# A change to a kernel

A Trainium2 kernel in Tile. Each change is traced through the code before it is run; then its result is given, and at the end why.

## The inputs

From the reference program:

~~~python
D_MODEL = 2048
BATCH = 1
SEQ = 256
DEPTH = 1
ATT_HEADS = 8
ATT_KV_HEADS = 2
HEAD_DIM = 128
IDX_HEADS = 8
IDX_DIM = 64
TOPK_MAX = 256
Q_BLOCK = 128
ROPE_THETA = 10000.0
ATT_SCALE = HEAD_DIM ** -0.5
IDX_SCALE = (IDX_HEADS * IDX_DIM) ** -0.5
HG_HEADS = 8
HG_KEY_DIM = 128
HG_VAL_DIM = 128
HG_CHUNK = 64
N_GROUPS = 4
EXPERTS_PER_GROUP = 8
N_EXPERTS = N_GROUPS * EXPERTS_PER_GROUP
EXPERT_FF = D_MODEL // 4
EPS = 1e-6
IN_SPLITS = (ATT_HEADS * HEAD_DIM, ATT_KV_HEADS * HEAD_DIM, ATT_KV_HEADS * HEAD_DIM,
             IDX_HEADS * IDX_DIM, IDX_DIM, IDX_HEADS,
             HG_HEADS * HG_KEY_DIM, HG_HEADS * HG_KEY_DIM, HG_HEADS * HG_VAL_DIM, HG_HEADS * HG_VAL_DIM,
             D_MODEL, D_MODEL)
IN_WIDTH = sum(IN_SPLITS)
kernel_name = 'hybrid_dsa_hgrn2_hmoe_block'
_first_inputs = setup_inputs
_narrow_inputs = setup_inputs
~~~

The reference program's inputs, by name, type and shape:

~~~text
x: float32 [1, 256, 2048]
c: float32 [1, 2048]
positions: int32 [1, 256]
w_ada: float32 [1, 2048, 12288]
b_ada: float32 [1, 12288]
g_norm1: float32 [1, 2048]
w_in: float32 [1, 2048, 10312]
g_head: float32 [1, 8, 128]
hg_lower_bounds: float32 [2, 1024]
w_attn_up: float32 [1, 1024, 2048]
w_hgrn_up: float32 [1, 1024, 2048]
w_out: float32 [1, 2048, 2048]
g_norm2: float32 [1, 2048]
w_router_group: float32 [1, 2048, 4]
b_router_group: float32 [1, 4]
w_router_expert: float32 [1, 2048, 32]
b_router_expert: float32 [1, 32]
w_exp_gate: float32 [1, 32, 2048, 512]
w_exp_up: float32 [1, 32, 2048, 512]
w_exp_down: float32 [1, 32, 512, 2048]
g_final: float32 [2048]
~~~

## The kernel

This version passes the check below. Parts that the changes do not touch are left out, as marked.

~~~python
from contextlib import ExitStack
import numpy as np
import concourse.bass as bass
from concourse import mybir
F32 = mybir.dt.float32
F32R = mybir.dt.float32r
I32 = mybir.dt.int32
AF = mybir.ActivationFunctionType
OP = mybir.AluOpType
AX = mybir.AxisListType
PSUM = bass.MemoryType.PSUM
D = 2048
S = 256
KT = D // 128
EPS = 1e-6
ATT_SCALE = 128 ** -0.5
IDX_SCALE = 512 ** -0.5
TOPK = 64
NEG = -1.0e30
LOWEST = -3.0e38
TAKEN = -3.3e38
C_HQ, C_HF, C_HI, C_HOG, C_GA, C_GH = 2120, 3144, 4168, 5192, 6216, 8264
N_EXP, CAP, FF = 32, 64, 512
R2 = 6
def _two_pi():
    parts, rest = [], 2 * np.pi
    for _ in range(2):
        m, e = np.frexp(rest)
        p = float(np.ldexp(np.floor(m * 4096), e - 12))
        parts.append(p)
        rest -= p
    return parts + [float(np.float32(rest))]
TWO_PI = _two_pi()
K_ID, K_IOTA, K_KEEP = 0, 128, 192
K_U, K_V, K_SU, K_NC, K_INV, K_CH, K_N = 192, 320, 448, 576, 704, 800, 802
def constants():
    k = np.zeros((128, K_N), np.float32)
    i = np.arange(128)
    same = (i[:, None] // 64) == (i[None, :] // 64)
    k[:, K_ID:K_ID + 128] = np.eye(128)
    k[:, K_U:K_U + 128] = same & (i[:, None] <= i[None, :])
    k[:, K_V:K_V + 128] = same & (i[:, None] > i[None, :])
    k[:, K_SU:K_SU + 128] = i[:, None] < i[None, :]
    k[:, K_NC:K_NC + 128] = i[None, :] > i[:, None]
    for c0, dim in ((K_INV, 128), (K_INV + 64, 64)):
        k[:, c0:c0 + dim // 2] = np.power(np.float32(10000.0), -np.arange(0, dim, 2, dtype=np.float32) / np.float32(dim))
    k[:, K_IOTA:K_IOTA + 64] = np.arange(64)
    k[:, K_CH] = i < 64
    k[:, K_CH + 1] = i >= 64
    return k
class Block:
    def __init__(self, nc, tc, a, tap=None):
        self.nc, self.tc, self.a = nc, tc, a
        self.tap = tap or (lambda name, ap: None)
        with ExitStack() as ctx:
            self.ctx = ctx
            self.cst = ctx.enter_context(tc.tile_pool(name="cst", bufs=1))
            self.big = ctx.enter_context(tc.tile_pool(name="big", bufs=1))
            self.psum = ctx.enter_context(tc.tile_pool(name="ps", bufs=1, space=PSUM))
            self.n = 0
            self.sec = "a"
            with tc.tile_pool(name="dense", bufs=1, reuse_waits="tile") as self.dn:
                self.prepare()
                self.router_weights()
                self.first_columns()
                self.side = [self.attention(), self.hgrn()]
                self.middle_columns()
                self.merge()
                self.project()
            with tc.tile_pool(name="moe", bufs=1, reuse_waits="tile") as self.moe:
                self.experts()
    def name(self, s):
        self.n += 1
        return f"{self.sec}_{s}{self.n}"
    def t8(self, shape, dt=F32):
        return self.big.tile(shape, dt, name=self.name("t8"), tag="t8", bufs=8)
    def t2(self, shape, dt=F32, tag="t2"):
        return self.dn.tile(shape, dt, name=self.name("t2"), tag=tag, bufs=25)
    def t1(self, shape, dt=F32):
        return self.dn.tile(shape, dt, name=self.name("t1"), tag="t1", bufs=6)
    def sm(self, shape, dt=F32):
        n = int(np.prod(shape[1:]))
        return self.dn.tile(shape, dt, name=self.name("sm"), tag="sm" if n <= 32 else "smm", bufs=40 if n <= 32 else 8)
    def keep(self, shape, dt=F32):
        return self.cst.tile(shape, dt, name=self.name("c"))
    def keepd(self, shape, dt=F32):
        return self.dn.tile(shape, dt, name=self.name("d"))
    def step(self, n=1):
        sec = self.sec
        for _ in range(n):
            while self.side:
                try:
                    next(self.side[0])
                    break
                except StopIteration:
                    self.side.pop(0)
        self.sec = sec
    def acc(self):
        return self.psum.tile([128, 512], F32, name=self.name("acc"), tag="acc", bufs=4)
    def misc(self):
        return self.psum.tile([128, 512], F32, name=self.name("ps"), tag="misc", bufs=3)
    def adabank(self):
        return self.psum.tile([128, 512], F32, name=self.name("ada"), tag="ada", bufs=1)
    def unit(self, src, shape):
        t = self.big.tile(shape, F32, name=self.name("u"), tag="ring", bufs=4)
        self.nc.sync.dma_start(t, src)
        return t
    def rsqrt(self, v, n):
        nc = self.nc
        sh = self.sm([128, 32], I32)
        nc.vector.tensor_scalar(sh[:, :n], v.bitcast(I32), 1, None, op0=OP.logical_shift_right)
        yi = self.sm([128, 32], I32)
        nc.vector.tensor_scalar(yi[:, :n], sh[:, :n], -1.0, float(0x5F3759DF), op0=OP.mult, op1=OP.add)
        y = yi.bitcast(F32)[:, :n]
        t = self.sm([128, 32])
        for _ in range(3):
            if n <= 2:
                for i in range(n):
                    nc.vector.scalar_tensor_tensor(t[:, i:i + 1], y[:, i:i + 1], v[:, i:i + 1], y[:, i:i + 1],
                                                   op0=OP.mult, op1=OP.mult)
            else:
                nc.vector.tensor_mul(t[:, :n], y, y)
                nc.vector.tensor_mul(t[:, :n], t[:, :n], v)
            nc.vector.tensor_scalar(t[:, :n], t[:, :n], -0.5, 1.5, op0=OP.mult, op1=OP.add)
            nc.vector.tensor_mul(y, y, t[:, :n])
        return y
    def mean_eps(self, ss, n):
        v = self.sm([128, 32])
        self.nc.vector.tensor_scalar(v[:, :ss.shape[-1]], ss, 1.0 / n, EPS, op0=OP.mult, op1=OP.add)
        return v[:, :ss.shape[-1]]
    def split_psum(self, ps, hi, lo, scale=1.0):
        nc = self.nc
        nc.scalar.activation(hi, ps, AF.Copy, scale=scale)
        if scale == 1.0:
            nc.vector.tensor_sub(lo, ps, hi.bitcast(F32))
        else:
            nc.vector.scalar_tensor_tensor(lo, ps, scale, hi.bitcast(F32), op0=OP.mult, op1=OP.subtract)
    def split_w(self, raw, n):
        nc = self.nc
        hi = self.dn.tile([128, 2, n], F32R, name=self.name("wr"), tag="wr", bufs=3)
        lo = self.dn.tile([128, 2, n], F32R, name=self.name("wl"), tag="wl", bufs=3)
        nc.scalar.activation(hi, raw, AF.Copy)
        nc.vector.tensor_sub(lo, raw, hi.bitcast(F32))
        return hi, lo
    def product(self, src, nk, c0, n, left, ps):
        nc = self.nc
        v = src.rearrange("(j p) c -> p j c", p=128)
        for u in range(nk // 4):
            raw = self.unit(v[:, 4 * u:4 * u + 4, c0:c0 + n], [128, 4, n])
            for q in range(2):
                hi, lo = self.split_w(raw[:, 2 * q:2 * q + 2, :], n)
                for jj in range(2):
                    j = 4 * u + 2 * q + jj
                    for t in range(2):
                        lr, ll = left(j, t)
                        self.three(ps[t][:, :n], lr, ll, hi[:, jj, :], lo[:, jj, :], j == 0, j == nk - 1)
            self.next_ada()
            self.step()
    def three(self, out, lr, ll, hi, lo, start, stop):
        mm = self.nc.tensor.matmul
        mm(out, lr, hi, start=start, stop=False)
        mm(out, lr, lo, start=False, stop=False)
        mm(out, ll, hi, start=False, stop=stop)
    def prepare(self):
# ... lines 165 to 169 left out
        crow = self.dn.tile([16, 128], F32, name="crow")
        nc.sync.dma_start(crow, a["c"].rearrange("o (r f) -> (o r) f", f=128))
        nc.sync.dma_start(k, a["consts"][:, 0:K_KEEP])
        rows = self.dn.tile([128, 128], F32, name="rows")
# ... lines 174 to 177 left out
        for t in range(2):
            x = self.t8([128, D])
            (nc.sync, nc.scalar)[t].dma_start(x, a["x"][0, t * 128:(t + 1) * 128, :])
            self.xt.append(x)
        q.dma_start(kd, a["consts"][:, K_KEEP:])
        grow = self.dn.tile([16, 128], F32, name="grow")
# ... lines 184 to 186 left out
        self.U, self.V, self.SU, self.NC = [kd[:, i - K_KEEP:i - K_KEEP + 128] for i in (K_U, K_V, K_SU, K_NC)]
# ... lines 188 to 195 left out
        ps = self.misc()
# ... lines 197 to 202 left out
        self.ca = ca
        self.mod = {n: self.keep([128, 16]) for n in ("sc2", "sh2", "gt1", "gt2")}
        self.ada_i = 0
        cpad = self.keepd([128, 16, 32])
# ... lines 207 to 210 left out
        ps = self.misc()
# ... lines 212 to 216 left out
        nc.vector.tensor_scalar(self.bsc[:, 16:], cols[:, 64:80], 1.0, None, op0=OP.add)
        self.yT = [self.t8([128, 8, 256]) for _ in range(2)]
        s1 = self.sm([128, 2])
        for t in range(2):
# ... lines 221 to 235 left out
        ps = self.misc()
# ... lines 237 to 254 left out
        ps = self.misc()
# ... lines 256 to 259 left out
    def ada_turn(self, ps):
        nc = self.nc
        part = self.t2([128, 512])
        nc.scalar.activation(part, ps, AF.Copy)
        tp = self.misc()
        for i in range(4):
            nc.tensor.transpose(tp[:, i * 128:(i + 1) * 128], part[:, i * 128:(i + 1) * 128], self.ident)
        return tp.rearrange("p (i c r) -> p i c r", i=4, c=4)
    def next_ada(self):
# ... lines 269 to 271 left out
        self.ada_i += 1
        name, base = (("sc2", 64), ("sh2", 48), ("gt1", 32), ("gt2", 80))[part]
        if j == 0:
            self.ada_ps = self.adabank()
# ... lines 276 to 279 left out
        if j == KT - 1:
            v = self.ada_turn(self.ada_ps)
            add = self.bsc[:, 16:32] if name == "sc2" else self.cols[:, base:base + 16]
            out = self.mod[name].rearrange("p (c i) -> p i c", c=4)
            self.nc.vector.tensor_add(out, v[:, :, :, 0], add.rearrange("p (c i) -> p i c", c=4))
    def first_columns(self):
# ... lines 286 to 288 left out
        va = a["w_ada"][0].rearrange("(j p) c -> p j c", p=128)
        self.hr = [self.t8([128, 8, 256], F32R) for _ in range(2)]
        self.hl = [self.t8([128, 8, 256], F32R) for _ in range(2)]
        self.zi = [self.dn.tile([128, 584], F32, name=self.name("zi"), tag="zi", bufs=2) for _ in range(2)]
        cols = [(0, 512), (512, 512), (1024, 512), (1536, 292), (1828, 292), (2120, 512), (2632, 512)]
# ... lines 294 to 310 left out
        for g in range(4):
            ps = bank[g]
            v = self.ada_turn(ps)[:, :, :, 0]
            G = self.sm([128, 4, 2])
# ... lines 315 to 321 left out
            for i in range(4):
# ... lines 323 to 325 left out
                nc.vector.tensor_scalar(h, self.yT[j // 8][:, j % 8, :], G[:, i, 0:1], G[:, i, 1:2], op0=OP.mult, op1=OP.add)
                nc.scalar.activation(hr, h, AF.Copy)
                nc.vector.tensor_sub(hl, h, hr.bitcast(F32))
            for c, (c0, n) in enumerate(cols):
# ... lines 330 to 338 left out
                for t in range(2):
                    if g == 0:
                        if n == 512:
                            z[t][c] = self.t2([128, 512])
                        else:
                            z[t][c] = self.zi[t][:, c0 - 1536:c0 - 1536 + n]
                        nc.scalar.activation(z[t][c], acc[t][:, :n], AF.Copy)
                    else:
                        nc.vector.tensor_add(z[t][c], z[t][c], acc[t][:, :n])
# ... lines 348 to 357 left out
    def left_h(self, j, t):
        s = slice(t * 128, (t + 1) * 128)
        return self.hr[j // 8][:, j % 8, s], self.hl[j // 8][:, j % 8, s]
# ... lines 361 to 400 left out
    def attention(self):
# ... lines 402 to 416 left out
        for t in range(2):
# ... lines 418 to 422 left out
            nc.tensor.transpose(ps[:, :128], ik2, self.ident)
            nc.scalar.activation(ikT[:, t * 128:(t + 1) * 128], ps[:, :128], AF.Copy)
        for t in range(2):
            self.rope(self.ziq[t], 8, 32, t, 64)
# ... lines 427 to 429 left out
            q = self.t2([128, 512])
            nc.scalar.activation(q, ps, AF.Copy)
            iqT.append(q)
            yield
# ... lines 434 to 467 left out
        for t in range(2):
            self.rope(self.zkv[t][:, 0:256], 2, 64, t, 0)
            ps = self.misc()
            for g in range(2):
                nc.tensor.transpose(ps[:, g * 128:(g + 1) * 128], self.zkv[t][:, g * 128:(g + 1) * 128], self.ident)
            nc.scalar.activation(kT[:, :, t * 128:(t + 1) * 128], ps[:, :256].rearrange("p (g s) -> p g s", g=2), AF.Copy)
            yield
            self.sec = "att"
        self.yaT = [self.t8([128, 8, 256], F32R) for _ in range(2)]
        for t in range(2):
            nk = 128 * (t + 1)
            for g in range(2):
# ... lines 480 to 484 left out
                qT = self.t2([128, 512])
                nc.scalar.activation(qT, ps, AF.Copy)
                P = []
                for i2 in range(2):
# ... lines 489 to 495 left out
                    L = self.t2([128, 2, 256])
# ... lines 497 to 511 left out
                for b in range(t + 1):
# ... lines 513 to 515 left out
                    pT = self.t2([128, 512])
                    nc.scalar.activation(pT, ps, AF.Copy)
                    nc.tensor.matmul(out, self.zkv[b][:, 256 + g * 128:256 + (g + 1) * 128], pT, start=b == 0, stop=b == t)
                s = slice(t * 128, (t + 1) * 128)
# ... lines 520 to 524 left out
    def dense_columns(self, c0):
        ps = [self.acc(), self.acc()]
        self.product(self.a["w_in"][0], KT, c0, 512, self.left_h, ps)
        return ps
    def gate2(self, dst, ps, tmp):
        self.nc.scalar.activation(tmp, ps, AF.Tanh, scale=0.5)
        self.nc.vector.scalar_tensor_tensor(dst, tmp, 1.0, ps, op0=OP.add, op1=OP.mult)
    def middle_columns(self):
# ... lines 533 to 537 left out
        for hh in range(2):
            AB = []
            for i in range(2):
                ps = self.misc()
                self.spread(self.lbc[:, 8 * i + 4 * hh:8 * i + 4 * hh + 4], ps)
                x = self.t2([128, 512])
                nc.scalar.activation(x, ps, AF.Copy)
                AB.append(x)
            A, B = AB
# ... lines 547 to 554 left out
            for t in range(2):
                v = self.t2([128, 512])
                nc.scalar.activation(v, ps[t], AF.Copy)
                self.v[t][hh] = v
        self.hog_columns()
# ... lines 560 to 576 left out
    def heads(self, x):
        return x.rearrange("p (h d) -> p h d", d=128)
    def hgrn(self):
# ... lines 580 to 584 left out
        for i in range(2):
            m = self.t2([128, 4, 128])
            nc.gpsimd.memset(m, 0.0)
            attm.append(m)
        self.yhT = [self.t8([128, 8, 256], F32R) for _ in range(2)]
        state = [None, None]
        late = []
        for hh in range(2):
            for t in range(2):
# ... lines 594 to 616 left out
                T = []
                for src in (qd, kd):
                    ps = self.misc()
                    for h in range(4):
                        nc.tensor.transpose(ps[:, h * 128:(h + 1) * 128], src[:, h * 128:(h + 1) * 128], self.ident)
                    d = self.t2([128, 4, 128])
                    nc.scalar.activation(d, self.heads(ps), AF.Copy)
                    T.append(d)
                qdT, kdT = T
                ps = self.misc()
                for h in range(4):
                    mm(ps[:, h * 128:(h + 1) * 128], kdT[:, h, :], qdT[:, h, :], start=True, stop=True)
                am = attm[hh]
                nc.vector.copy_predicated(am, keepm[:, None, :].to_broadcast([128, 4, 128]), self.heads(ps))
                yield
                self.sec = "hgrn"
                o = self.misc()
                for h in range(4):
                    mm(o[:, h * 128:(h + 1) * 128], am[:, h, :], v[:, h * 128:(h + 1) * 128], start=h == 0,
                       stop=False, skip_group_check=True)
                for c in range(2):
                    rows = slice(64 * c, 64 * c + 64)
                    st = state[hh]
                    if st is not None:
                        for h in range(4):
                            mm(o[rows, h * 128:(h + 1) * 128], qdT[:, h, rows], st[:, h, :], start=False, stop=True,
                               skip_group_check=True)
                    if t == 1 and c == 1:
                        break
                    up = self.misc()
                    for h in range(4):
                        mm(up[:, h * 128:(h + 1) * 128], ke[rows, h * 128:(h + 1) * 128], v[rows, h * 128:(h + 1) * 128],
                           start=True, stop=True)
                    new = self.t2([128, 4, 128])
                    if st is None:
                        nc.vector.tensor_copy(new, self.heads(up))
                    else:
                        for h in range(4):
                            nc.vector.scalar_tensor_tensor(new[:, h, :], st[:, h, :], dec[:, h, c:c + 1],
                                                           up[:, h * 128:(h + 1) * 128], op0=OP.mult, op1=OP.add)
                    state[hh] = new
                yield
                self.sec = "hgrn"
                on = self.t2([128, 4, 128])
                nc.scalar.activation(on, self.heads(o), AF.Copy)
                s2 = self.t2([128, 4, 128])
                nc.vector.tensor_mul(s2, on, on)
                ss = self.sm([128, 4])
                nc.vector.tensor_reduce(ss, s2, axis=AX.X, op=OP.add)
                r = self.rsqrt(self.mean_eps(ss, 128), 4)
                late.append((t, hh, on, r))
                yield
        for t, hh, on, r in late:
            while self.og[t][hh] is None:
                yield
            self.sec = "hgo"
            for h in range(4):
                nc.vector.scalar_tensor_tensor(on[:, h, :], on[:, h, :], r[:, h:h + 1],
                                               self.og[t][hh][:, h * 128:(h + 1) * 128], op0=OP.mult, op1=OP.mult)
            ps = self.misc()
            for h in range(4):
                nc.tensor.transpose(ps[:, h * 128:(h + 1) * 128], on[:, h, :], self.ident)
            s = slice(t * 128, (t + 1) * 128)
            self.split_psum(self.heads(ps), self.yhT[0][:, 4 * hh:4 * hh + 4, s], self.yhT[1][:, 4 * hh:4 * hh + 4, s])
            yield
        self.tap("yhT", self.yhT[0].bitcast(F32))
    def spread(self, col, ps):
        nc = self.nc
        dg = self.t2([128, 512])
        for i in range(4):
            nc.vector.tensor_scalar(dg[:, i * 128:(i + 1) * 128], self.ident, col[:, i:i + 1], None, op0=OP.mult)
        nc.tensor.matmul(ps, self.ones, dg, start=True, stop=True)
    def gates(self):
        self.sec = "gate"
        self.sig = [[None] * 8 for _ in range(2)]
        for c in range(8):
            ps = self.dense_columns(C_GA + 512 * c)
            for t in range(2):
                g = self.t2([128, 512])
                self.nc.scalar.activation(g, ps[t], AF.Tanh, scale=0.5)
                self.sig[t][c] = g
    def left_of(self, pair):
        def left(j, t):
            s = slice(t * 128, (t + 1) * 128)
            return pair[0][:, j, s], pair[1][:, j, s]
        return left
    def left_m(self, j, t):
        s = slice(t * 128, (t + 1) * 128)
        return self.mT[j // 8][0][:, j % 8, s], self.mT[j // 8][1][:, j % 8, s]
    def merge(self):
        self.sec = "up"
        nc, a = self.nc, self.a
        self.sec = "up"
        self.mT = [[self.t8([128, 8, 256], F32R) for _ in range(2)] for _ in range(2)]
        for c in range(4):
            for k, (w, left) in enumerate((("w_attn_up", self.yaT), ("w_hgrn_up", self.yhT))):
                ps = [self.acc(), self.acc()]
                self.product(a[w][0], 8, 512 * c, 512, self.left_of(left), ps)
                for t in range(2):
                    m = self.sig[t][4 * k + c]
                    nc.vector.scalar_tensor_tensor(m, m, 1.0, ps[t], op0=OP.add, op1=OP.mult)
            for t in range(2):
                m = self.sig[t][c]
                nc.vector.tensor_add(m, m, self.sig[t][4 + c])
                ps = self.misc()
                for i in range(4):
                    nc.tensor.transpose(ps[:, i * 128:(i + 1) * 128], m[:, i * 128:(i + 1) * 128], self.ident)
                s = slice(t * 128, (t + 1) * 128)
                g, j = c // 2, 4 * (c % 2)
                self.split_psum(self.heads(ps), self.mT[g][0][:, j:j + 4, s], self.mT[g][1][:, j:j + 4, s], scale=0.5)
    def router_weights(self):
        nc, a = self.nc, self.a
        q = nc.gpsimd
        wr = self.keepd([128, KT, 36])
        q.dma_start(wr[:, :, 0:4], a["w_router_group"][0].rearrange("(j p) e -> p j e", p=128))
        q.dma_start(wr[:, :, 4:36], a["w_router_expert"][0].rearrange("(j p) e -> p j e", p=128))
        br = self.keepd([128, 36])
        q.dma_start(br[:, 0:4], a["b_router_group"].to_broadcast([128, 4]))
        q.dma_start(br[:, 4:36], a["b_router_expert"].to_broadcast([128, 32]))
        self.wr, self.br = wr, br
        self.rev = self.keepd([128, 8])
        nc.vector.tensor_scalar(self.rev, self.k[:, K_IOTA:K_IOTA + 8], -1.0, 8.0, op0=OP.mult, op1=OP.add)
    def router_bias(self):
        nc = self.nc
        sh2, G2 = self.mod["sh2"], self.mod["sc2"]
        nc.vector.tensor_mul(G2, G2, self.cols[:, 112:128])
        tr = self.sm([128, 36])
        nc.vector.tensor_scalar(tr, self.wr[:, 0, :], sh2[:, 0:1], None, op0=OP.mult)
        for j in range(1, KT):
            nc.vector.scalar_tensor_tensor(tr, self.wr[:, j, :], sh2[:, j:j + 1], tr, op0=OP.mult, op1=OP.add)
        ps = self.misc()
        nc.tensor.matmul(ps[:, 0:36], self.ones, tr, start=True, stop=True)
        nc.vector.tensor_add(self.br, self.br, ps[:, 0:36])
        nc.vector.tensor_mul(self.wr, self.wr, G2[:, :, None].to_broadcast([128, KT, 36]))
    def project(self):
        self.sec = "out"
        nc, a = self.nc, self.a
        self.router_bias()
        self.x2 = [self.t8([128, D]) for _ in range(2)]
        ss = [self.sm([128, 4]) for _ in range(2)]
        rt = self.misc()
        for c in range(4):
            s = slice(512 * c, 512 * c + 512)
            gp = self.misc()
            self.spread(self.mod["gt1"][:, 4 * c:4 * c + 4], gp)
            gt = self.t2([128, 512])
            nc.scalar.activation(gt, gp, AF.Copy)
            ps = [self.acc(), self.acc()]
            self.product(a["w_out"][0], KT, 512 * c, 512, self.left_m, ps)
            x2 = []
            for t in range(2):
                x = self.t2([128, 512])
                nc.gpsimd.dma_start(x, a["x"][0, t * 128:(t + 1) * 128, s])
                x2.append(self.x2[t][:, s])
                nc.vector.tensor_mul(x2[t], ps[t], gt)
                nc.vector.tensor_add(x2[t], x2[t], x)
                scr = self.t2([128, 512])
                nc.scalar.activation(scr, x2[t], AF.Square, accum_out=ss[t][:, c:c + 1])
            for t in range(2):
                tp = self.misc()
                for i in range(4):
                    nc.tensor.transpose(tp[:, i * 128:(i + 1) * 128], x2[t][:, i * 128:(i + 1) * 128], self.ident)
                xT = self.t2([128, 512])
                if t:
                    nc.vector.tensor_copy(xT, tp)
                else:
                    nc.scalar.activation(xT, tp, AF.Copy)
                for i in range(4):
                    nc.tensor.matmul(rt[:, 64 * t:64 * t + 36], xT[:, i * 128:(i + 1) * 128], self.wr[:, 4 * c + i, :],
                                     start=c == 0 and i == 0 and t == 0, stop=c == 3 and i == 3, skip_group_check=True)
        rstd = self.keep([128, 2])
        v = self.sm([128, 2])
        for t in range(2):
            nc.vector.tensor_reduce(v[:, t:t + 1], ss[t], axis=AX.X, op=OP.add)
        r = self.rsqrt(self.mean_eps(v, D), 2)
        nc.vector.tensor_copy(rstd, r)
        self.rstd = rstd
        self.route(rt)
    def route(self, rt):
        self.sec = "route"
        nc = self.nc
        V = nc.vector
        T = lambda n, m: self.sm([128, n, m])
        g, e = T(2, 4), T(8, 8)
        for t in range(2):
            for out, c0, n in ((e[:, 4 * t:4 * t + 4, :].rearrange("p g e -> p (g e)"), 4, 32), (g[:, t, :], 0, 4)):
                V.scalar_tensor_tensor(out, rt[:, 64 * t + c0:64 * t + c0 + n], self.rstd[:, t:t + 1], self.br[:, c0:c0 + n],
                                       op0=OP.mult, op1=OP.add)
        self.tap("g", g)
        self.tap("e", e)
        def first(v, r, n):
            mx, eq, m = T(r, 1), T(r, n), T(r, 1)
            V.tensor_reduce(mx, v, axis=AX.X, op=OP.max)
            V.tensor_tensor(eq, v, mx.to_broadcast([128, r, n]), op=OP.is_equal)
            V.tensor_mul(eq, eq, self.rev[:, None, 0:n].to_broadcast([128, r, n]))
            V.tensor_reduce(m, eq, axis=AX.X, op=OP.max)
            V.tensor_tensor(eq, eq, m.to_broadcast([128, r, n]), op=OP.is_equal)
            return mx, eq
        m1, o1 = first(e, 8, 8)
        gmax, og = first(g, 2, 4)
        e2 = T(8, 8)
        V.scalar_tensor_tensor(e2, o1, LOWEST, e, op0=OP.mult, op1=OP.add)
        eg = T(2, 4)
        V.tensor_sub(eg, g, gmax.to_broadcast([128, 2, 4]))
        nc.scalar.activation(eg, eg, AF.Exp)
        m2, o2 = first(e2, 8, 8)
        pg = T(2, 1)
        V.tensor_reduce(pg, eg, axis=AX.X, op=OP.add)
        sel = self.keepd([128, 2, 32])
        self.comb = self.keep([128, 2, 32])
        sel8 = sel.rearrange("p t (g e) -> p (t g) e", e=8)
        comb8 = self.comb.rearrange("p t (g e) -> p (t g) e", e=8)
        og1 = og.rearrange("p t g -> p (t g)")[:, :, None].to_broadcast([128, 8, 8])
        V.tensor_add(sel8, o1, o2)
        V.tensor_mul(sel8, sel8, og1)
        ex = T(8, 1)
        V.tensor_sub(ex, m2, m1)
        nc.scalar.activation(ex, ex, AF.Exp)
        den = T(8, 1)
        V.tensor_scalar(den, ex, 1.0, None, op0=OP.add)
        d24 = den.rearrange("p (t g) o -> p t (g o)", t=2)
        V.tensor_mul(d24, d24, pg.to_broadcast([128, 2, 4]))
        V.reciprocal(den, den)
        V.tensor_mul(d24, d24, og)
        V.tensor_mul(comb8, o2, ex.to_broadcast([128, 8, 8]))
        V.tensor_add(comb8, comb8, o1)
        V.tensor_mul(comb8, comb8, den.to_broadcast([128, 8, 8]))
        pos = self.misc()
        su = self.SU
        nc.tensor.matmul(pos[:, 0:32], su, sel[:, 0, :], start=True, stop=True)
        nc.tensor.matmul(pos[:, 32:64], su, sel[:, 1, :], start=False, stop=False, skip_group_check=True)
        nc.tensor.matmul(pos[:, 32:64], self.ones, sel[:, 0, :], start=False, stop=True, skip_group_check=True)
        self.pos = self.keep([128, 2, 32])
        V.scalar_tensor_tensor(self.pos, pos[:, 0:64].rearrange("p (t e) -> p t e", t=2), 1.0, sel, op0=OP.add, op1=OP.mult)
        V.tensor_scalar(self.pos, self.pos, -1.0, None, op0=OP.add)
        self.over = self.keep([128, 2, 32])
        V.tensor_scalar(self.over, self.pos, float(CAP) - 0.5, None, op0=OP.is_gt)
        cnt = self.sm([128, 1])
        V.tensor_reduce(cnt, self.over.rearrange("p t e -> p (t e)"), axis=AX.X, op=OP.add)
        V.tensor_mul(self.over, self.over, self.comb)
        ps = self.misc()
        nc.tensor.matmul(ps[:, 0:1], self.ones, cnt, start=True, stop=True)
        self.flag = self.keep([128, 1], I32)
        V.tensor_copy(self.flag, ps[:, 0:1])
        self.tap("pos", self.pos)
        self.tap("comb", self.comb)
        for t in range(2):
            self.tap(f"x2{t}", self.x2[t])
    def room(self, shape):
        tag, pool = self.ring_order[self.ring_i % len(self.ring_order)]
        self.ring_i += 1
        bufs = {"ring": 4, "t8": 8, "ring2": R2}[tag]
        return pool.tile(shape, F32, name=self.name("u"), tag=tag, bufs=bufs)
    def slot(self, src, shape):
        t = self.room(shape)
        self.nc.sync.dma_start(t, src)
        return t
    def mt(self, shape, tag, bufs):
        return self.moe.tile(shape, F32, name=self.name(tag), tag=tag, bufs=bufs)
    def experts(self):
        self.sec = "moe"
        nc, a = self.nc, self.a
        V = nc.vector
        mm = nc.tensor.matmul
        self.ring_i = 0
        self.ring_order = [("ring", self.big)] * 4 + [("t8", self.big)] * 4 + [("ring2", self.moe)] * R2
        self.z = [self.t8([128, D]) for _ in range(2)]
        gt2 = self.moe.tile([128, D], F32, name="gt2")
        for c in range(4):
            ps = self.rows_of(self.mod["gt2"][:, 4 * c:4 * c + 4])
            V.tensor_copy(gt2[:, 512 * c:512 * c + 512], ps)
        iota = self.k[:, K_IOTA:K_IOTA + CAP]
        wg = a["w_exp_gate"][0].rearrange("e (j p) f -> e p j f", p=128)
        wu = a["w_exp_up"][0].rearrange("e (j p) f -> e p j f", p=128)
        wd = a["w_exp_down"][0].rearrange("e (j p) d -> e p j d", p=128)
        for g4 in range(N_EXP // 4):
            P = []
            for t in range(2):
                p = self.mt([128, 4, CAP], "P", 4)
                for i in range(4):
                    e = 4 * g4 + i
                    V.tensor_scalar(p[:, i, :], iota, self.pos[:, t, e:e + 1], self.rstd[:, t:t + 1], op0=OP.is_equal, op1=OP.mult)
                P.append(p.rearrange("p e s -> p (e s)"))
            xg = []
            if g4:
                self.gather(P, xg, KT)
            for pr in range(2):
                e0 = 4 * g4 + 2 * pr
                gT = []
                for i in range(2):
                    e = e0 + i
                    sl = slice((2 * pr + i) * CAP, (2 * pr + i + 1) * CAP)
                    gu = self.acc()
                    for u in range(4):
                        wgu = [self.slot(w[e, :, 4 * u:4 * u + 4, :], [128, 4, FF]) for w in (wg, wu)]
                        self.gather(P, xg, 4 * u + 4)
                        for jj in range(4):
                            j = 4 * u + jj
                            for k in range(2):
                                mm(gu[64 * k:64 * k + 64, :], xg[j][:, sl], wgu[k][:, jj, :], start=j == 0, stop=j == KT - 1,
                                   skip_group_check=True)
                    gs = self.mt([128, FF], "gu", 2)
                    V.tensor_copy(gs, gu)
                    ps = self.misc()
                    for f in range(4):
                        nc.tensor.transpose(ps[:, f * 128:(f + 1) * 128], gs[:, f * 128:(f + 1) * 128], self.ident)
                    v = ps.rearrange("p (f s) -> p f s", f=4)
                    si = self.mt([128, 4, CAP], "si", 2)
                    nc.scalar.activation(si, v[:, :, 0:CAP], AF.Silu)
                    h = self.mt([128, 4, CAP], "hT", 4)
                    V.tensor_mul(h, si, v[:, :, CAP:2 * CAP])
                    gT.append(h)
                ps = self.misc()
                for t in range(2):
                    p = self.mt([128, 2, CAP], "Pc", 4)
                    for i in range(2):
                        V.tensor_scalar(p[:, i, :], iota, self.pos[:, t, e0 + i:e0 + i + 1], self.comb[:, t, e0 + i:e0 + i + 1],
                                        op0=OP.is_equal, op1=OP.mult)
                    nc.tensor.transpose(ps[:, t * 128:(t + 1) * 128], p.rearrange("p e s -> p (e s)"), self.ident)
                sc = self.mt([128, 256], "S", 2)
                nc.scalar.activation(sc, ps[:, 0:256], AF.Copy)
                if e0 == N_EXP - 2:
                    self.prepare_finish()
                for c in range(4):
                    s = slice(512 * c, 512 * c + 512)
                    wdd = [self.slot(wd[e0 + i, :, :, s], [128, 4, 512]) for i in range(2)]
                    yp = self.acc()
                    for f in range(4):
                        for i in range(2):
                            mm(yp[64 * i:64 * i + 64, :], gT[i][:, f, :], wdd[i][:, f, :], start=f == 0, stop=f == 3,
                               skip_group_check=True)
                    ys = self.mt([128, 512], "ys", 4)
                    V.tensor_mul(ys, yp, gt2[:, s])
                    for t in range(2):
                        ps = self.misc()
                        mm(ps, sc[:, t * 128:(t + 1) * 128], ys, start=True, stop=True)
                        V.tensor_add(self.z[t][:, s], (self.x2 if e0 == 0 else self.z)[t][:, s], ps)
                    if e0 == N_EXP - 2:
                        self.scale_columns(c)
        self.overflow(wg, wu, wd, gt2)
        for t in range(2):
            self.tap(f"z{t}", self.z[t])
        self.finish()
    def overflow(self, wg, wu, wd, gt2):
        nc, tc = self.nc, self.tc
        V = nc.vector
        mm = nc.tensor.matmul
        n = nc.values_load(self.flag[0:1, 0:1], min_val=0, max_val=2 * S)
        with tc.If(n > 0):
            P = []
            for t in range(2):
                p = self.mt([128, 2, 128], "P", 4)
                V.memset(p, 0.0)
                V.tensor_scalar(p[:, t, :], self.ident, self.rstd[:, t:t + 1], None, op0=OP.mult)
                P.append(p.rearrange("p e s -> p (e s)"))
            self.ring_i, self.ring_order = 0, [("ring", self.big)] * 2
            room = [self.room([128, 8, 256]) for _ in range(2)]
            self.ring_i, self.ring_order = 0, [("ring2", self.moe)] * R2
            xg = self.gather(P, [], KT, [room[j // 8][:, j % 8, :] for j in range(KT)])
            with tc.For_i(0, N_EXP, 1) as e:
                pg = [self.acc(), self.acc()]
                pu = [self.acc(), self.acc()]
                one = bass.ds(e, 1)
                for u in range(4):
                    wgu = [self.slot(w[one, :, 4 * u:4 * u + 4, :].rearrange("o p j f -> p (o j) f"), [128, 4, FF]) for w in (wg, wu)]
                    for jj in range(4):
                        j = 4 * u + jj
                        for t in range(2):
                            for k, ps in ((0, pg), (1, pu)):
                                mm(ps[t], xg[j][:, t * 128:(t + 1) * 128], wgu[k][:, jj, :], start=j == 0, stop=j == KT - 1)
                hT = []
                for t in range(2):
                    h = self.mt([128, FF], "ys", 4)
                    nc.scalar.activation(h, pg[t], AF.Silu)
                    V.tensor_mul(h, h, pu[t])
                    ps = self.misc()
                    for f in range(4):
                        nc.tensor.transpose(ps[:, f * 128:(f + 1) * 128], h[:, f * 128:(f + 1) * 128], self.ident)
                    x = self.mt([128, FF], "gu", 2)
                    V.tensor_copy(x, ps)
                    hT.append(x)
                for c in range(4):
                    s = slice(512 * c, 512 * c + 512)
                    w = self.slot(wd[one, :, :, s].rearrange("o p j d -> p (o j) d"), [128, 4, 512])
                    for t in range(2):
                        ps = self.misc()
                        for f in range(4):
                            mm(ps, hT[t][:, f * 128:(f + 1) * 128], w[:, f, :], start=f == 0, stop=f == 3)
                        y = self.mt([128, 512], "ys", 4)
                        V.tensor_mul(y, ps, gt2[:, s])
                        z = self.z[t][:, s]
                        V.scalar_tensor_tensor(z, y, self.over[:, t, one], z, op0=OP.mult, op1=OP.add)
            for c in range(4):
                self.scale_columns(c)
    def gather(self, P, xg, upto, room=None):
        nc = self.nc
        while len(xg) < upto:
            j = len(xg)
            ps = self.misc()
            for t in range(2):
                nc.tensor.matmul(ps[:, 0:256], self.x2[t][:, j * 128:(j + 1) * 128], P[t], start=t == 0, stop=t == 1)
            x = room[j] if room else self.mt([128, 256], "xg", 22)
            nc.scalar.activation(x, ps[:, 0:256], AF.Identity, scale=self.mod["sc2"][:, j:j + 1], bias=self.mod["sh2"][:, j:j + 1])
            xg.append(x)
        return xg
    def rows_of(self, col):
        dg = self.mt([128, 512], "ys", 4)
        for i in range(4):
            self.nc.vector.tensor_scalar(dg[:, i * 128:(i + 1) * 128], self.ident, col[:, i:i + 1], None, op0=OP.mult)
        ps = self.acc()
        self.nc.tensor.matmul(ps, self.ones, dg, start=True, stop=True)
        return ps
    def prepare_finish(self):
        nc = self.nc
        self.zg = [self.t8([128, D]) for _ in range(2)]
        self.ss = [self.mt([128, 4], "ss", 2) for _ in range(2)]
        self.gf = []
        for c in range(4):
            ps = self.rows_of(self.gfin[:, 4 * c:4 * c + 4])
            for i in range(2):
                x = self.mt([128, 256], "xg", 22)
                nc.scalar.activation(x, ps[:, 256 * i:256 * i + 256], AF.Copy)
                self.gf.append(x)
    def scale_columns(self, c):
        nc = self.nc
        for t in range(2):
            z = self.z[t][:, 512 * c:512 * c + 512]
            scr = self.mt([128, 512], "ys", 4)
            nc.scalar.activation(scr, z, AF.Square, accum_out=self.ss[t][:, c:c + 1])
            for i in range(2):
                s = slice(512 * c + 256 * i, 512 * c + 256 * i + 256)
                nc.vector.tensor_mul(self.zg[t][:, s], self.z[t][:, s], self.gf[2 * c + i])
    def finish(self):
        self.sec = "fin"
        nc, a = self.nc, self.a
        V = nc.vector
        v = self.mt([128, 2], "s2", 2)
        for t in range(2):
            V.tensor_reduce(v[:, t:t + 1], self.ss[t], axis=AX.X, op=OP.add)
        self.sm = lambda shape, dt=F32: self.moe.tile(shape, dt, name=self.name("sm"), tag="sm", bufs=8)
        r = self.rsqrt(self.mean_eps(v, D), 2)
        for c in range(4):
            s = slice(512 * c, 512 * c + 512)
            nc.scalar.activation(self.zg[0][:, s], self.zg[0][:, s], AF.Copy, scale=r[:, 0:1])
            V.tensor_scalar(self.zg[1][:, s], self.zg[1][:, s], r[:, 1:2], None, op0=OP.mult)
            for t in range(2):
                nc.sync.dma_start(a["out"][0, t * 128:(t + 1) * 128, s], self.zg[t][:, s])
def body(nc, tc, a, tap=None):
    Block(nc, tc, a, tap)
_INS = ["x", "c", "positions", "w_ada", "b_ada", "g_norm1", "w_in", "g_head", "hg_lower_bounds", "w_attn_up", "w_hgrn_up",
        "w_out", "g_norm2", "w_router_group", "b_router_group", "w_router_expert", "b_router_expert",
        "w_exp_gate", "w_exp_up", "w_exp_down", "g_final"]
def kernel(**inputs):
    import concourse.bacc as bacc
    import concourse.tile as tile
    from concourse.bass_utils import run_bass_kernel_spmd
    nc = bacc.Bacc("TRN2", target_bir_lowering=False, num_devices=1)
    arrays = {n: np.ascontiguousarray(inputs[n]) for n in _INS}
    arrays["consts"] = constants()
    a = {n: nc.dram_tensor(n, v.shape, mybir.dt.from_np(v.dtype), kind="ExternalInput").ap() for n, v in arrays.items()}
    a["out"] = nc.dram_tensor("out", (1, S, D), F32, kind="ExternalOutput").ap()
    with tile.TileContext(nc) as tc:
        body(nc, tc, a)
    r = run_bass_kernel_spmd(nc, [arrays], core_ids=[0])
    return r.results[0]["out"]
~~~

## The check

Each version is built for the chip and then run in the instruction-level simulator with its race detector on. The run must end, and the outputs must be finite and agree with the reference within bounds. A version can fail by a data race, a semaphore race, a deadlock, NaN or inf, wrong values, a read of memory that it has not written, or a refusal by the build. The simulator fills memory that was never written with NaN and refuses most reads of bytes that still belong to an earlier tile. Tile gives a tile its slot at its first write; tiles of one tag take their slots in the order in which the code first writes them, while other ready work may be reordered; a deadlock over slots is found when the kernel is built.

## Change 1, to the kernel above

~~~diff
--- before.py
+++ after.py
@@ -21,7 +21,7 @@
 TAKEN = -3.3e38
 C_HQ, C_HF, C_HI, C_HOG, C_GA, C_GH = 2120, 3144, 4168, 5192, 6216, 8264
 N_EXP, CAP, FF = 32, 64, 512
-R2 = 6
+R2 = 7
 def _two_pi():
     parts, rest = [], 2 * np.pi
     for _ in range(2):
@@ -753,6 +753,7 @@
         nc, a = self.nc, self.a
         self.router_bias()
         self.x2 = [self.t8([128, D]) for _ in range(2)]
+        self.gt2 = self.t8([128, D])
         ss = [self.sm([128, 4]) for _ in range(2)]
         rt = self.misc()
         for c in range(4):
@@ -761,6 +762,9 @@
             self.spread(self.mod["gt1"][:, 4 * c:4 * c + 4], gp)
             gt = self.t2([128, 512])
             nc.scalar.activation(gt, gp, AF.Copy)
+            gp = self.misc()
+            self.spread(self.mod["gt2"][:, 4 * c:4 * c + 4], gp)
+            nc.scalar.activation(self.gt2[:, s], gp, AF.Copy)
             ps = [self.acc(), self.acc()]
             self.product(a["w_out"][0], KT, 512 * c, 512, self.left_m, ps)
             x2 = []
@@ -879,12 +883,9 @@
         V = nc.vector
         mm = nc.tensor.matmul
         self.ring_i = 0
-        self.ring_order = [("ring", self.big)] * 4 + [("t8", self.big)] * 4 + [("ring2", self.moe)] * R2
+        self.ring_order = [("ring", self.big)] * 4 + [("t8", self.big)] * 3 + [("ring2", self.moe)] * R2
         self.z = [self.t8([128, D]) for _ in range(2)]
-        gt2 = self.moe.tile([128, D], F32, name="gt2")
-        for c in range(4):
-            ps = self.rows_of(self.mod["gt2"][:, 4 * c:4 * c + 4])
-            V.tensor_copy(gt2[:, 512 * c:512 * c + 512], ps)
+        gt2 = self.gt2
         iota = self.k[:, K_IOTA:K_IOTA + CAP]
         wg = a["w_exp_gate"][0].rearrange("e (j p) f -> e p j f", p=128)
         wu = a["w_exp_up"][0].rearrange("e (j p) f -> e p j f", p=128)
~~~

### Trace

1. The hunks in order.
- `R2 = 7`: tag "ring2" in pool "moe" goes from 6 to 7 buffers of [128, 4, 512] F32, 8 KiB per partition each.
- `project`: `self.gt2 = self.t8([128, D])` adds one 8 KiB tile of tag "t8", which has 8 buffers.
- `project` loop: a second `gp` from tag "misc", a `spread` of `self.mod["gt2"]` (one t2 tile `dg`, one matmul), and a ScalarE copy into `self.gt2[:, s]`.
- `experts`: `ring_order` becomes 4 ring, 3 t8 and 7 ring2, still 14 entries. The moe tile "gt2" and its four `rows_of` calls go. The local `gt2` is now `self.gt2`.

2. Space. The moe pool loses one [128, 2048] F32 tile (8192 bytes) and gains one ring2 buffer of 4 x 512 x 4 = 8192 bytes. Tag "t8" keeps 8 buffers. The net growth is zero.

3. Is `self.mod["gt2"]` finished when `project` reads it? `next_ada` walks four parts of 16 steps each, so it needs 64 calls, with "gt2" last. `product` calls it once per unit of four k-tiles. The printed column ranges put two 512-wide columns each under C_HF, C_HI and C_HOG, since the first columns end at 3144. If each goes through `product`, that is 6 x 4 = 24 calls. `gates` adds 8 x 4 = 32 and `merge` 8 x 2 = 16, for 72 in total. Parts of `next_ada` and `middle_columns` are left out, so this is an estimate, but it covers 64 before `project` starts.

4. The new write. `spread(..., gp)` writes a whole [128, 512] bank by matmul with `start=True`. ScalarE then copies it to SBUF columns `s`, and c = 0..3 cover 0..2047. `out = ones.T @ diag(col)` places the modulation value in every row, as `rows_of` did. ScalarE may read PSUM, and the output is SBUF. The value read later by `V.tensor_mul(ys, yp, gt2[:, s])` is therefore written, under that name.

5. PSUM tag "misc", 3 buffers, in `project`. `rt` holds one across the loop. The first `gp` dies at `nc.scalar.activation(gt, gp, AF.Copy)`, and the second dies at its own copy. Both can be live beside `rt`. A later `tp` or `ada_turn` waits only for these copies, which depend on no later misc tile. The `dg` tile draws from 25 t2 buffers and dies at the matmul. This place closes.

6. Tag "t8" entering `project`. In `merge` the four `mT` tiles stand beside yaT (2) and yhT (2), which makes 8. After `merge` the latter four are free. The two `x2` tiles and `gt2` take three of them while `mT` feeds the products: 4 + 3 = 7. It fits.

7. Tag "t8" in the early expert loop. `mT` is released after the last `w_out` product. Live are x2 (2) and gt2 (1), then z (2) from the first `V.tensor_add(self.z[t][:, s], ...)`. That is 5, which leaves 3 slots. `ring_order` has 3 t8 entries at positions 4, 5 and 6 modulo 14. A middle pair of loads at positions (4, 5) takes two slots and the pair (6, 7) takes one t8 and one ring2, so the loop proceeds.

8. Does the last pair still fit when `zg` appears? `prepare_finish` runs at e0 = 30 and calls `self.zg = [self.t8([128, D]) for _ in range(2)]`. The first writes come in `scale_columns(0)`, which writes both zg[0] and zg[1] after c = 0.

9. Which older tiles could be released by then? `overflow` runs after the loop. Its `gather` reads `self.x2[t]`, its loop body reads `gt2[:, s]` and updates `self.z`, and the final `scale_columns` writes `zg`. All these accesses are traced inside `tc.If(n > 0)` whatever the runtime count is. A release depends on every accessor, so x2 (2), gt2 (1), z (2) and zg (2) are all held: 7 of 8 slots. One slot remains for weights.

10. Ring positions for the last pair. Each `pr` pass takes 2 experts x 4 units x 2 = 16 gate/up slots and 4 x 2 = 8 down slots, 24 in all. Before e0 = 30 there are 15 passes, so `ring_i` = 360. After its gate/up loads it is 376, and 376 mod 14 = 12.
- c = 0: positions 12, 13, both ring2.
- c = 1: positions 0, 1, both ring.
- c = 2: positions 2, 3, both ring.
- c = 3: positions 4, 5, both t8.

11. At c = 3, `wdd` therefore asks for two t8 tiles. The first takes the only slot left once older weight tiles drain. Can it be released before the second is loaded? The matmuls run `for f in range(4): for i in range(2)`, so `wdd[1]` is read at f = 0, i = 1, ahead of the last read of `wdd[0]` at f = 3. These matmuls all write one bank of one PSUM tile, `yp`, and there Tile gives two TensorE instructions queue order, in the order of the code. Both tiles must be present at once.

12. Could another holder free a slot? x2 waits for the overflow gather, gt2 for this c = 3 multiply and the overflow, and z and zg for the finish. The overflow block is a single unit that updates `z`, so it must follow the c = 3 additions to `z`, and those need `yp`. The second down load waits for a slot whose release waits for that load. Could the c = 3 loads get their slots before zg? Tiles of one tag are first written in code order, and both zg tiles are first written at c = 0, so they come first.

13. Does the same count agree with the earlier version? There the modulation row sat in the moe pool, so x2, z and zg held 6 slots and two remained. Positions 4 and 5 were also t8, and the pair needed exactly two. The constants agree; moving gt2 consumed the spare slot.

14. Remaining place: overflow's `ring_order` uses only ring and ring2, so it adds no t8 demand. The values in gt2 are equivalent, and no access reads unwritten bytes. The slot cycle at e0 = 30, c = 3 does not depend on timing, and slot allocation meets it while the kernel is built. The forecast is a deadlock over tag "t8".

Verdict before the run: it deadlocks (chance of passing: 4 in 100).

### Result

The version deadlocked.

~~~text
DeadlockException: Deadlock detected!
Tile moe_u2466_10749 (needed by I-10750, InstDMACopy from kernel.py::876) is waiting for a slot of tag 't8' of pool 'big' (bufs=8); all of that tag's slots are held by moe_t81307_6534, moe_t81308_6535, moe_t82421_10612, moe_t82422_10613, moe_u2465_10747, out_t81131_5676, out_t81132_5677, out_t81133_5678.
If the tiles on a line above must be live at the same time, raise bufs= for their tag or give some of them another tag.
  line 1079, in kernel: with tile.TileContext(nc) as tc:
~~~

## Trying a fix

Steps 9 to 12 found it. moe_u2466_10749 is the second c = 3 load, moe_u2465_10747 the first; moe_t81307/1308 are z, moe_t82421/2422 zg, out_t81131/1132 x2 and out_t81133 gt2. The ring needs its t8 entries off positions 4 and 5.

~~~diff
--- before.py
+++ after.py
@@ -884,5 +884,5 @@
         mm = nc.tensor.matmul
         self.ring_i = 0
-        self.ring_order = [("ring", self.big)] * 4 + [("t8", self.big)] * 3 + [("ring2", self.moe)] * R2
+        self.ring_order = [("ring", self.big)] * 4 + [("ring2", self.moe)] * 2 + [("t8", self.big)] * 3 + [("ring2", self.moe)] * (R2 - 2)
         self.z = [self.t8([128, D]) for _ in range(2)]
         gt2 = self.gt2
~~~

The t8 entries move to positions 6, 7 and 8. The last down loads use 12, 13 and 0 to 5, so no weight asks for t8 after zg. Earlier, x2, gt2 and z hold five slots and three weights fit. The last t8 weights, at 370 to 372, drain before zg. Buffers and space are unchanged. The remaining risk is a second fault, perhaps in the overflow loop, whose 12 loads now rotate over seven ring2 buffers, or in values. Chance of passing: 90 in 100.

The patched version passed the check.

The patched version passed; it was not run on a chip. The patch cures the fault and keeps all the change set out to do, with 14 ring entries still; it only moves the three `t8` entries behind two of the `ring2` entries. "The ring needs its t8 entries off positions 4 and 5" asks too much by the count: one buffer was free, so moving one of the two should do. No run tested that, nor whether the overflow branch was taken.

## Why change 1 failed

The deciding rule is that each live tile holds one of its tag's fixed number of slots, and that two tiles read alternately by one run of matmuls into one PSUM tile must both hold a slot. The first half is in the message, the second in the order of the `f` and `i` loops. Before the change the modulation row sat in pool "moe", so six long-lived tiles left two `t8` buffers for the same pair of loads.

On a chip. The build stops while the instructions are being ordered, so no program exists and nothing reaches a chip.

The trace in hindsight. Steps 8 to 11 and the cycle in step 12 decided it and hold: seven long-lived `t8` tiles, index 376, and a last pair at entries 4 and 5. One clause of step 12 is false: `finish` reads `zg` but not `z`. The last use of `z` is in the `scale_columns` calls of `overflow`, as step 9 implies, and these also come after the c = 3 additions, so the cycle stands. Step 13 gives the right reason why the original kernel builds. Step 3 rested partly on left-out lines of `next_ada` and `middle_columns`; the failing build does not test its 72 calls. The patched version keeps the early read of `self.mod["gt2"]` and passes the comparison with the reference, which supports that the value is ready there without confirming the count of calls.

To carry over. When a tile that lives to the end moves into a tag that a weight ring also uses, count the live tiles of that tag at the last trips, where the output tiles appear, and compute which ring entries those loads meet. Taking one of that tag's entries out of the ring does not help if two loads needed together still land on that tag while only one slot is free.
